# A change to a kernel

A Trainium2 kernel in raw Bass. Each change is traced through the code before it is run; then its result is given, and at the end why.

## The inputs

From the reference program:

~~~python
D_MODEL = 1024
BATCH = 1
SEQ = 256
DEPTH = 2
HEAD_DIM = 64
DIFF_HEADS = 4
DIFF_VDIM = 2 * HEAD_DIM
SB_HEADS = 8
DIFF_WIDTH = DIFF_HEADS * DIFF_VDIM
SB_WIDTH = SB_HEADS * HEAD_DIM
MIX_WIDTH = DIFF_WIDTH + SB_WIDTH
DIFF_QK = DIFF_HEADS * 2 * HEAD_DIM
SB_QK = SB_HEADS * HEAD_DIM
IN_WIDTH = 2 * DIFF_QK + DIFF_WIDTH + 2 * SB_QK + SB_WIDTH
Q_BLOCK = 128
PEER_HEADS = 8
N_KEYS = 128
N_EXPERTS = N_KEYS * N_KEYS
PEER_TOPK = 16
HALF_Q = 128
QUERY_DIM = 2 * HALF_Q
TOKEN_CHUNK = 128
DEEPNORM_ALPHA = (2.0 * DEPTH) ** 0.25
DEEPNORM_BETA = (8.0 * DEPTH) ** -0.25
LN_EPS = 1e-5
RMS_EPS = 1e-5
DH = 64
QBLK = 128
NSA_HEADS = 8
NSA_GROUPS = 2
NSA_R = NSA_HEADS // NSA_GROUPS
L_CMP = 32
D_CMP = 16
CMP_HIDDEN = 128
L_SLC = 64
N_SEL = 8
WINDOW = 512
MLA_HEADS = 4
MLA_NOPE = 64
MLA_ROPE = 32
MLA_V = 64
MLA_Q_LORA = 384
MLA_KV_LORA = 128
ROPE_THETA = 10000.0
FOX_HEADS = 4
XA_HEADS = 4
MEM_LEN = 256
D_FF = 4 * D_MODEL
T5_BUCKETS = 32
T5_MAX_DIST = 128
NEG = -1e30
def setup_inputs(seed=0):
    out = dict(first_inputs(seed))
    for name, value in second_inputs(seed + 1).items():
        if name != "x":
            out[name + "_2"] = value
    return out
def setup_inputs(seed=0):
    import zlib
    import numpy as np
    out = dict(_drawn_inputs(seed))
    spreads = {}
    factors = {'lam_q2': 3.022,
     'subln_g': 4.596,
     'cmp_pe_2': 7.113,
     'mla_q_norm_2': 8.0,
     'mla_kv_norm_2': 8.0}
    for name, (base, spread) in spreads.items():
        noise = np.random.default_rng([zlib.crc32(name.encode()), seed]).standard_normal(out[name].shape)
        drawn = base * np.exp(spread * noise) if base else spread * noise
        out[name] = __import__('jax').numpy.asarray(drawn.astype(out[name].dtype))
    for name, factor in factors.items():
        out[name] = (out[name] * factor).astype(out[name].dtype)
    return out
~~~

## The kernel

This version passes the check below. Parts that the changes do not touch are left out, as marked.

~~~python
import itertools
import math
from contextlib import ExitStack
import numpy as np
import concourse.bass as bass
from concourse import mybir
F32 = mybir.dt.float32
F32R = mybir.dt.float32r
U32 = mybir.dt.uint32
ALU = mybir.AluOpType
ACT = mybir.ActivationFunctionType
AX = mybir.AxisListType
P = 128
SEQ, D = 256, 1024
TT = SEQ // P
KC = D // P
LAYERS = 2
SLOTS = 4
TILE = 2048
NEG = -1e30
ALPHA = (2.0 * LAYERS) ** 0.25
HD = 64
# ... lines 23 to 28 left out
A_EXP = A_WQ + 8
N_EXPERTS = 16384
PAIRS = N_EXPERTS // 256
A_LN2 = A_EXP + 2 * PAIRS
# ... lines 33 to 42 stand in the diff
B_XV = B_MEM + 1
B_LN1 = B_XV + 1
B_XQ = B_LN1 + 1
B_XO = B_XQ + 1
# ... lines 47 to 53 left out
BLK = 16
GATES = SEQ * P // 2
BF16 = mybir.dt.bfloat16
ARENA = GATES + BLK * 512 + 2 * TILE + 2 * KC * SEQ + 2 * (P + 4 * P // 2) * 4
# ... lines 58 to 64 stand in the diff
for _name, _n in [("ident", P), ("flip", P), ("tri", P), ("ones", P), ("iota", P), ("alibi", 4 * 256), ("causal", 256),
                  ("strict", 384), ("negstrict", 384), ("cum", 256), ("rope", 64), ("cmpok", 30), ("bucket", 384),
                  ("eps", 3)]:
    CONST[_name] = slice(_at, _at + _n)
    _at += _n
CONST_COLS = _at
N_CMP = 15
A_LAM, A_SUBG, A_LINI, A_LOUT, A_GB = 0, 256, 257, 258, 260
B_UQ, B_UKV, B_W2, B_PE, B_QN, B_KVN, B_BF, B_GB = 0, 1152, 1664, 1792, 1856, 1859, 1860, 1864
UNITS_A = 8
NSA_U, MLA_U, FOX_U, XA_U = 16, 4, 4, 4
UNITS_B = NSA_U + MLA_U + FOX_U + XA_U
# ... lines 77 to 89 left out
def program(nc, stream, x_in, consts, table, scratch, out):
    ctx = ExitStack()
    with ctx:
# ... lines 93 to 97 left out
        xT = sb("xT", [P, KC, SEQ])
# ... lines 99 to 115 left out
        ps = [ctx.enter_context(nc.psum_tensor(f"ps{i}", [P, 512], F32)) for i in range(8)]
        ident, tri, ones, iota = (cs[:, CONST[n]] for n in ("ident", "tri", "ones", "iota"))
# ... lines 118 to 149 left out
        def chunks(k):
            return slot(k).rearrange("p (c n) -> p c n", c=KC)
        slot_full = [sem(f"slot_full{s}") for s in range(SLOTS)]
        tile_done = sem("tile_done")
# ... lines 154 to 161 left out
        def arrived(eng, block, l, k, i=0):
            base = l * PA if block == 1 else l * PB + LAYERS * PA
            eng.wait_ge(slot_full[k % SLOTS], (base + i + (k // SLOTS + 1)) * 16)
        def finished(eng, block, l, k, i=0):
            base = l * A_TILES if block == 1 else l * B_TILES + LAYERS * A_TILES
            eng.wait_ge(tile_done, base + 4 * i + (k + 2))
# ... lines 168 to 180 left out
        def up_tokens(w, src, bank, n=256):
            for tt in range(TT):
                for c in range(KC):
                    last = nc.tensor.matmul(ps[bank][:, tt * 256:tt * 256 + n], src[:, c, tt * P:(tt + 1) * P],
                                            w[:, c, 0:n], start=(c == 0), stop=(c == KC - 1))
            return last
# ... lines 187 to 194 left out
        def down_by_tokens(tiles, first, ready=None):
# ... lines 196 to 212 left out
            for which in range(len(tiles)):
                some(1, 1, which).then_inc(tile_done, 1)
# ... lines 215 to 224 left out
        def norm_read(pe, n):
            pe.wait_ge(ln_x, n * TT + TT)
            pe.sem_inc(tile_done, 1)
# ... lines 228 to 237 left out
        def act_turned(act, m, tt, first, last, which=None):
            for c in range(first, last):
                if c % 4 == 0:
                    act.wait_ge(xt_mm, m * 4 + (2 * tt + c // 4 + 1))
                to, src = xT[:, c, tt * P:(tt + 1) * P], ps[4 + 2 * tt + c // 4][:, c % 4 * P:(c % 4 + 1) * P]
# ... lines 243 to 248 left out
        def act_norm(act, n, which, other=None):
# ... lines 250 to 309 left out
        def pe_units(pe, base, units, scores, values, fill=None, lead=None, banks=None):
            def score(u):
                if u >= 2 and banks is None:
                    pe.wait_ge(sm_max, base + (u - 1))
                bank = ps[4 + u % 2 if banks is None else banks[u]]
                out = bank[:, :].rearrange("p (m k) -> p m k", m=2)[:, :, 0:units[u]["keys"]]
                scores(units[u], out).then_inc(sc_mm, 1)
            def turn(u):
                pe.wait_ge(sm_p, base + (u + 1))
                if u >= 1:
                    pe.wait_ge(pt_ev, base + u)
                for m in range(units[u]["turned"]):
                    for kt in range(units[u]["keys"] // P):
                        last = nc.tensor.transpose(ps[6][:, (2 * m + kt) * P:(2 * m + kt + 1) * P],
                                                   E[:, u % 2, m, kt * P:(kt + 1) * P], ident)
                last.then_inc(pt_mm, 1)
            for u in range(2 if banks is None else len(units)):
                score(u)
            if lead is not None:
                lead()
            for u in range(len(units)):
                turn(u)
                if u + 2 < len(units) and banks is None:
                    score(u + 2)
                if fill is not None:
                    fill(u, 0)
                pe.wait_ge(pt_ev, base + (u + 1))
                for m in range(2):
                    last = values(units[u], m, PT[:, u % 2, m, :, :])
                last.then_inc(pv_mm, 1)
                if fill is not None:
                    fill(u, 1)
        def act_units(act, base, units, fill_out=None, after=None, banks=None):
            def exps(u):
# ... lines 344 to 347 left out
                for m in range(2):
                    raw = S[:, u % 2, m, 0:klen] if banks is None else ps[banks[u]][:, m * 256:m * 256 + klen]
# ... lines 350 to 353 left out
            for u in range(len(units)):
# ... lines 355 to 362 left out
                nc.scalar.activation(PT[:, u % 2, 0:maps, 0:n, :],
                                     ps[6][:, :].rearrange("p (m k q) -> p m k q", m=2, k=2)[:, 0:maps, 0:n, :],
                                     ACT.Copy).then_inc(pt_ev, 1)
                if after is not None:
                    after(u)
        def dve_units(dve, step, base, units, scale_probs, after=None, banks=None):
            def bias(u):
# ... lines 370 to 374 left out
                raw = ps[4 + u % 2 if banks is None else banks[u]][:, :]\
                    .rearrange("p (m k) -> p m k", m=2)[:, :, 0:klen]
                if banks is not None:
                    nc.vector.tensor_reduce(negmax[:, u % 2, :], raw, AX.X, ALU.max, negate=True).then_inc(sm_max, 1)
# ... lines 379 to 410 left out
        S = room(1024).rearrange("p (u m k) -> p u m k", u=2, m=2)
# ... lines 412 to 468 left out
        hi_ready, lo_ready, xh_ready, xl_ready = sem("hi_ready"), sem("lo_ready"), sem("xh_ready"), sem("xl_ready")
# ... lines 470 to 507 left out
        def pe_up(pe, k, s, g, i, j, between=None):
            pe.wait_ge(lo_ready, 2 * s + 8 * i + (2 * j + 2))
# ... lines 510 to 520 left out
            ins.then_inc(tile_done, 1)
# ... lines 522 to 526 left out
        def pe_down_block(pe, k, s, g, first, last):
            def add(i, j, opens=False):
                pe.wait_ge(lo_ready, 2 * s + 8 * i + (2 * j + 2))
# ... lines 530 to 534 left out
                ins.then_inc(tile_done, 1)
# ... lines 536 to 544 left out
            def add_last_two(i):
                pe.wait_ge(lo_ready, 2 * s + 8 * i + 6)
# ... lines 547 to 550 left out
                pe.wait_ge(lo_ready, 2 * s + 8 * i + 8)
# ... lines 552 to 556 left out
                for half in range(2):
                    ins = products(2, 1, 1, half)
                    if half:
                        ins.then_inc(tile_done, 1)
# ... lines 561 to 564 left out
                ins.then_inc(tile_done, 1)
# ... lines 566 to 575 left out
        def pe_project(pe, kind, k, s, j, bank):
            pe.wait_ge(lo_ready, 2 * s + (2 * j + 2))
# ... lines 578 to 591 left out
        def act_high_half(act, k, j, hf):
            n = slice(1024 * hf, 1024 * hf + 1024)
            nc.scalar.activation(tile_h[:, j % 2, n], slot(k + j)[:, n], ACT.Copy).then_inc(hi_ready, 1)
        def dve_low_half(dve, k, s, j, hf):
            n = slice(1024 * hf, 1024 * hf + 1024)
            dve.wait_ge(hi_ready, 2 * s + (2 * j + hf + 1))
            nc.vector.tensor_tensor(low_of(k + j)[:, n], slot(k + j)[:, n], tile_h[:, j % 2, n].bitcast(F32),
                                    ALU.subtract).then_inc(lo_ready, 1)
        def act_high(act, block, l, k, i, j, free=False):
# ... lines 601 to 603 left out
            for hf in range(2):
                n = slice(1024 * hf, 1024 * hf + 1024)
                nc.scalar.activation(tile_h[:, j % 2, n], slot(k + j)[:, n], ACT.Copy).then_inc(hi_ready, 1)
# ... lines 607 to 623 left out
        def act_down_block(act, block, l, k, g, func, between=None, begun=False):
            def part(i, first):
                for j in range(4):
# ... lines 627 to 631 left out
                    nc.scalar.activation(w_hl[j % 2][:, 0, :], hbuf[:, bass.ds(4 * i + j, 1), :].rearrange("p o n -> p (o n)"),
                                         ACT.Copy).then_inc(wh_ready, 1)
# ... lines 634 to 638 left out
        def dve_low(dve, k, s, i, j):
            for hf in range(2):
                n = slice(1024 * hf, 1024 * hf + 1024)
                dve.wait_ge(hi_ready, 2 * s + 8 * i + (2 * j + hf + 1))
                nc.vector.tensor_tensor(low_of(k + j)[:, n], slot(k + j)[:, n], tile_h[:, j % 2, n].bitcast(F32),
                                        ALU.subtract).then_inc(lo_ready, 1)
# ... lines 645 to 669 left out
        def act_split_x(act):
            nc.scalar.activation(x_h[:, :, :], xT[:, :, :], ACT.Copy).then_inc(xh_ready, 1)
# ... lines 672 to 675 left out
        def pe_early(pe, l, n, bank):
# ... lines 677 to 686 left out
            last.then_inc(tile_done, 1)
        def act_early_high(act, l, n):
# ... lines 689 to 692 left out
            for hf in range(2):
                part = slice(1024 * hf, 1024 * hf + 1024)
                nc.scalar.activation(early_h[n % 3][:, part], slot(k)[:, part], ACT.Copy).then_inc(eh_ready, 1)
        def pool_early_lows(pool, l):
            for n in range(AHEAD):
                k = early_tile(n)
                for hf in range(2):
                    part = slice(1024 * hf, 1024 * hf + 1024)
                    pool.wait_ge(eh_ready, l * (2 * AHEAD) + (2 * n + hf + 1))
# ... lines 702 to 710 left out
        def pe_block1(pe, l):
            def small_and_norm_read():
                norm_read(pe, 2 * l)
                pe.wait_ge(small_read, l + 1)
                pe.sem_inc(tile_done, 1)
            arrived(pe, 1, l, A_PROJ)
            up_as_turned(pe, 2 * l, chunks(A_PROJ), 4, small_and_norm_read).then_inc(tile_done, 1)
            pe.wait_ge(xl_ready, 2 * l + 1)
            for j in range(1, 6):
                if 2 <= j < 4:
                    pe.wait_ge(proj_ev, l * 12 + (j - 1))
                pe_project(pe, "features" if j < 4 else "tokens", A_PROJ, l * SPLIT_A - 1, j,
                           first_bank(j)).then_inc(tile_done, 1)
# ... lines 724 to 731 left out
            def proj_run(at, end):
                for n, m in (divmod(a, 16) for a in range(at, end)):
# ... lines 734 to 736 left out
                    if m % 8 == 0:
                        pe.wait_ge(lo_ready, 2 * (l * SPLIT_A - 1) + (2 * j + m // 8 + 1))
# ... lines 739 to 745 left out
                    if m == 15:
                        last.then_inc(tile_done, 1)
# ... lines 748 to 789 left out
            for j in range(2):
                arrived(pe, 1, l, A_PROJ + 10 + j)
                pe.wait_ge(o_copied, l * TT + (j + 1))
                up_tokens(chunks(A_PROJ + 10 + j), xT, j).then_inc(tile_done, 1)
# ... lines 794 to 803 left out
            for h in range(8):
# ... lines 805 to 807 left out
                if h % 4 == 3:
                    last.then_inc(tile_done, 1)
# ... lines 810 to 818 left out
            def norm_and_keys_read():
                norm_read(pe, 2 * l + 1)
                pe.wait_ge(keys_ready, l + 1)
                pe.sem_inc(tile_done, 1)
# ... lines 823 to 833 left out
            for h in range(8):
# ... lines 835 to 840 left out
                else:
# ... lines 842 to 844 left out
                    up.then_inc(tile_done, 1)
# ... lines 846 to 852 left out
            def early_up(j):
# ... lines 854 to 856 left out
                else:
                    arrived(pe, 1, l, A_EXP + j)
                    up_features(chunks(A_EXP + j), xT, 4 + j % 2).then_inc(tile_done, 1)
# ... lines 860 to 878 left out
            for j in range(EARLY, BLK):
# ... lines 880 to 882 left out
                for m in range(16):
# ... lines 884 to 886 left out
                    fb, c = divmod(m, KC)
                    last = nc.tensor.matmul(ps[4 + j % 2][:, fb * SEQ:(fb + 1) * SEQ], w[:, c, fb * P:(fb + 1) * P],
                                            xT[:, c, :], start=(c == 0), stop=(c == KC - 1))
                last.then_inc(tile_done, 1)
# ... lines 891 to 902 left out
        def act_block1(act, l):
# ... lines 904 to 908 left out
            def proj_out(j, bank):
                finished(act, 1, l, A_PROJ + j)
                src = ps[bank][:, :].rearrange("p (a n) -> p a n", a=2)
                n = j % 6
                if 2 <= j < 4:
                    act.wait_ge(pad_ready, l + 1)
                    keys_out(kpad, 2 * (j - 2), src).then_inc(proj_ev, 1)
                elif n < 4:
                    to = 8 * (j // 6) + 2 * n
                    scale = HD ** -0.5 if n < 2 else 1.0
                    nc.scalar.activation(qk[:, to:to + 2, :], src, ACT.Copy, scale=scale).then_inc(proj_ev, 1)
                else:
                    c = 512 * (j // 6) + (n - 4) * 256
                    nc.scalar.activation(vt[:, :, c:c + 256], src, ACT.Copy).then_inc(proj_ev, 1)
# ... lines 923 to 940 left out
            for tt in range(TT):
                nc.scalar.activation(O[:, tt, :], ps[tt][:, :], ACT.Copy).then_inc(o_copied, 1)
# ... lines 943 to 946 left out
            def sb_out(pair):
                act.wait_ge(z_pv, l * 8 + (2 * pair + 2))
                nc.scalar.activation(mixT[:, 4 + pair, :], ps[6 + pair % 2][:, 0:SEQ], ACT.Copy).then_inc(z_out, 1)
# ... lines 950 to 978 left out
            nc.scalar.activation(keys, slot(A_KEYS), ACT.Copy).then_inc(keys_ready, 1)
            act_norm(act, l * 2, 0)
            def queries_out(h):
                finished(act, 1, l, A_WQ + h)
                nc.scalar.activation(q2[:, 2 * h:2 * h + 2, :], ps[4 + h % 2][:, :].rearrange("p (a n) -> p a n", a=2),
                                     ACT.Copy).then_inc(wq_ev, 1)
            def scores_out(h):
                act.wait_ge(key_mm, l * 8 + (h + 1))
                nc.scalar.activation(sc[:, :, 2 * h:2 * h + 2, :],
                                     ps[6 + h % 2][:, :].rearrange("p (t s n) -> p t s n", t=TT, s=2),
                                     ACT.Copy).then_inc(key_ev, 1)
# ... lines 990 to 1007 left out
            for tt in range(TT):
                act.wait_ge(sel_mm, l * TT + (tt + 1))
                nc.scalar.activation(selT[:, 0:3, tt * P:(tt + 1) * P, :],
                                     ps[tt][:, 0:3 * P].rearrange("p (s t) -> p s t", s=3).unsqueeze(3)
                                     .to_broadcast([P, 3, P, 2]), ACT.Copy).then_inc(sel_ev, 1)
            act_apply(act, 1, l, A_EXP, (EARLY - 1) // 4, (EARLY - 1) % 4, ACT.Gelu)
            def gate_out(base, n, at, b):
                act.wait_ge(hot_mm, base + n + (b + 3))
                nc.scalar.activation(arena[:, bass.ds(at, 512)], ps[6 + b][:, :], ACT.Copy).then_inc(gate_ev, 1)
            base = l * (2 * GROUPS)
            for j in range(EARLY, BLK):
                first, end = groups_ahead(16 * (j - EARLY)), groups_ahead(16 * (j - EARLY) + 16)
# ... lines 1020 to 1039 left out
        def dve_block1(dve, l):
# ... lines 1041 to 1049 left out
            dve.sem_inc(small_read, 1)
# ... lines 1051 to 1237 left out
        nq = room(4 * SEQ).rearrange("p (b n) -> p b n", b=4)
# ... lines 1239 to 1260 left out
        hid = room(64).rearrange("p (s n) -> p s n", s=2)
        kcT = room(32)
        vc = room(2 * HD)
# ... lines 1264 to 1285 left out
        b_ev, b_rms, b_root, b_scaled, c_mm, c_ev = (
            sem(n) for n in ("b_ev", "b_rms", "b_root", "b_scaled", "c_mm", "c_ev"))
        q_mm, kv_mm, kv_ev, mla_ready, mt_mm, mt_ev = (
            sem(n) for n in ("q_mm", "kv_mm", "kv_ev", "mla_ready", "mt_mm", "mt_ev"))
        xb_ready, hid_act, kc_mm, kc_ev = sem("xb_ready"), sem("hid_act"), sem("kc_mm"), sem("kc_ev")
# ... lines 1291 to 1301 left out
        CN = [7, 15]
# ... lines 1303 to 1313 left out
        mix_units = []
        for pair in range(4):
            for qt in range(TT):
                for kind in (1, 2):
                    off = 0 if qt else P
                    mix_units.append(unit(kind, pair, qt, gate=gsig[:, qt, 2 * pair:2 * pair + 2, kind],
                                          table=[T[:, 2 * pair + m, off:256] for m in range(2)]))
        for pair in range(2):
            for qt in range(TT):
                mix_units.append(unit("mla", pair, qt, scale=96 ** -0.5))
        for pair in range(2):
            for qt in range(TT):
# ... lines 1326 to 1331 stand in the diff
            q = slice(qt * P, (qt + 1) * P)
            if kind in (1, 2):
                k = ks if kind == 1 else kw
                return nc.tensor.matmul(out, nq[:, pair, q], k[:, pair // 2, :, 0:w["keys"]], start=True, stop=True)
# ... lines 1336 to 1343 left out
            nc.tensor.matmul(out, fq[:, pair, q], fk[:, pair, :, 0:w["keys"]], start=True, stop=False,
                             skip_group_check=True)
            for m in range(2):
# ... lines 1347 to 1349 left out
                if qt:
                    last = nc.tensor.matmul(out[:, m, P:SEQ], lfb[:, 1, h, :], cum[:, 0:P], start=False, stop=True,
                                            skip_group_check=True)
            return last
        def b_values(w, m, pt):
            kind, pair, qt = w["kind"], w["pair"], w["qt"]
            part = slice(64 * m, 64 * m + 64)
            col = qt * P
# ... lines 1358 to 1360 left out
            elif kind == "mla":
                bank, col, v = pair, col + SEQ, (lambda kt: mv2[:, kt, h, :])
            elif kind == "fox":
                bank, col, v = 2 + pair, col + SEQ, (lambda kt: fv[:, kt, h * HD:(h + 1) * HD])
# ... lines 1365 to 1371 left out
            if kind == 2:
                g = pair // 2
                last = nc.tensor.matmul(out, vc[:, g * HD:(g + 1) * HD], PcT[:, qt, h, :],
                                        start=False, stop=True, skip_group_check=True)
            return last
        def pe_block2(pe, l):
            norm = 2 * LAYERS + 3 * l
            def small_and_norm_read():
                norm_read(pe, norm)
                pe.wait_ge(small_read, LAYERS + l + 1)
                pe.sem_inc(tile_done, 1)
            arrived(pe, 2, l, B_PROJ)
            up_as_turned(pe, norm, chunks(B_PROJ), 4, small_and_norm_read).then_inc(tile_done, 1)
            pe.wait_ge(xl_ready, 2 * LAYERS + 2 * l + 1)
            for j in range(1, 11):
                if j >= 4:
# ... lines 1388 to 1398 stand in the diff
                w = slot(B_CMP + j).rearrange("p (l n) -> p l n", l=16)
                for i in range(16):
# ... lines 1401 to 1407 stand in the diff
                    last = nc.tensor.transpose(ps[tt][:, c * P:(c + 1) * P], cqkv[:, tt, c * P:(c + 1) * P], ident)
                last.then_inc(c_mm, 1)
            pe.wait_ge(hid_act, l * 2 + 2)
            for half in range(2):
# ... lines 1412 to 1418 stand in the diff
            lf = flf.rearrange("p (t h) -> p t h", t=TT)
# ... lines 1420 to 1425 stand in the diff
                t = slice(tt * P, (tt + 1) * P)
                for c in range(3):
                    last = nc.tensor.matmul(ps[2 + tt][:, 0:384], cT[:, c, t], w_uq[:, c, :], start=(c == 0),
# ... lines 1429 to 1456 stand in the diff
            def gate_run(at, count):
                for n, m in (divmod(a, 16) for a in range(at, at + count)):
                    c, fb = divmod(m, 2)
# ... lines 1460 to 1466 stand in the diff
                                     skip_group_check=True)
                    nc.tensor.matmul(out, wh[:, c, part], x_l[:, c, :], start=False, stop=False, skip_group_check=True)
# ... lines 1469 to 1481 stand in the diff
                k = B_BR + i
                arrived(pe, 2, l, k)
                if i >= 2:
                    pe.wait_ge(br_used, l * 4 + (i - 1))
                w = chunks(k)
                for b, cc in enumerate(((0, 2, 4, 6), (1, 3), (5, 7))):
                    for fb in range(2):
                        for n, c in enumerate(cc):
                            last = nc.tensor.matmul(ps[4 * (i % 2) + b][:, fb * SEQ:(fb + 1) * SEQ],
                                                    w[:, c, fb * P:(fb + 1) * P],
                                                    oT[:, c, :], start=(n == 0), stop=(n == len(cc) - 1))
                last.then_inc(tile_done, 1)
            pe.wait_ge(br_used, l * 4 + 3)
            for j in range(2):
                arrived(pe, 2, l, B_MIX + j)
                down(slot(B_MIX + j), lambda i, tt: merged[:, 2 * j + i, tt * P:(tt + 1) * P], j == 0,
                     False).then_inc(tile_done, 1)
# ... lines 1499 to 1505 left out
            up_features(chunks(B_XK), chunks(B_MEM), 7).then_inc(tile_done, 1)
            pe_turn_x(pe, norm, [0])
            arrived(pe, 2, l, B_XV)
            up_tokens(chunks(B_XV), chunks(B_MEM), 0).then_inc(tile_done, 2)
# ... lines 1510 to 1512 left out
            up_as_turned(pe, norm + 1, chunks(B_XQ), 4, lambda: norm_read(pe, norm + 1)).then_inc(tile_done, 1)
# ... lines 1514 to 1522 left out
            up_as_turned(pe, norm + 2, chunks(B_MLP), 4, lambda: norm_read(pe, norm + 2)).then_inc(tile_done, 1)
# ... lines 1524 to 1531 left out
        done_b = LAYERS * UNITS_A
        def act_block2(act, l):
            dests = [nq[:, 0:2, :], nq[:, 2:4, :], kvc, ks, kw, fq, fk, vsw, fv, cqkv[:, :, 0:256], cqkv[:, :, 256:512],
# ... lines 1535 to 1537 left out
            act_split_x(act)
            act_high(act, 2, l, B_PROJ, 0, 1, free=True)
            for j in range(12):
                if j + 2 < 11:
# ... lines 1542 to 1548 stand in the diff
                    continue
                nc.scalar.activation(dests[j], src, ACT.Copy, scale=HD ** -0.5 if j in (0, 1, 5) else 1.0)\
                    .then_inc(b_ev, 1)
            act.wait_ge(b_ev, l * 12 + 12)
# ... lines 1553 to 1564 left out
            finished(act, 2, l, B_CMP + 1)
            for s in range(2):
                nc.scalar.activation(hid[:, s, 0:2 * N_CMP], ps[4][:, 2 * N_CMP * s:2 * N_CMP * (s + 1)],
                                     ACT.Gelu_apprx_tanh)\
# ... lines 1569 to 1580 stand in the diff
                act.wait_ge(kv_mm, l * 2 + (tt + 1))
                kv = ps[4 + tt][:, :].rearrange("p (h n) -> p h n", h=4)
                nc.scalar.activation(mk[:, tt, :, 0:HD], kv[:, :, 0:HD], ACT.Copy)
                nc.scalar.activation(mv2[:, tt, :, :], kv[:, :, HD:2 * HD], ACT.Copy).then_inc(kv_ev, 1)
            for tt in range(TT):
                act.wait_ge(cs_max, l * 2 + (tt + 1))
                s = cS[:, tt, :, 0:CN[tt]]
                nc.scalar.activation(s, s, ACT.Exp).then_inc(cs_exp, 1)
            for tt in range(TT):
# ... lines 1590 to 1602 stand in the diff
                nc.scalar.activation(sig[:, n // 3, n % 3, :], ps[7][:, :], ACT.Copy).then_inc(fill_ev, 1)
            def heads_out(b):
                act.wait_ge(pv_mm, done_b + l * UNITS_B + (20, 20, 22, 24)[b])
# ... lines 1606 to 1620 stand in the diff
            heads_out(3)
            gate_out(11)
            act.wait_ge(fill_ev, l * 12 + 12)
            for i in range(4):
                nc.scalar.activation(sig[:, i, :, :], sig[:, i, :, :], ACT.Sigmoid).then_inc(sig_ready, 1)
            norm = 2 * LAYERS + 3 * l
            def memory_out(i):
                finished(act, 2, l, (B_XK, B_XV)[i])
                src = ps[(7, 0)[i]][:, :].rearrange("p (a n) -> p a n", a=2)
                if i == 0:
                    act.wait_ge(pad_ready, LAYERS + 2 * l + 2)
                out = keys_out(xk, 0, src) if i == 0 else nc.scalar.activation(xv, src, ACT.Copy)
# ... lines 1633 to 1635 left out
            nc.scalar.activation(xq, ps[4][:, :].rearrange("p (a n) -> p a n", a=2), ACT.Copy,
                                 scale=HD ** -0.5).then_inc(x_ev, 1)
            act_units(act, done_b + l * UNITS_B + len(mix_units), mem_units, banks=MEM_BANKS)
            act.wait_ge(pv_mm, done_b + (l + 1) * UNITS_B)
            for b in range(2):
                nc.scalar.activation(xo[:, b, :], ps[b][:, 0:SEQ], ACT.Copy).then_inc(xo_ev, 1)
# ... lines 1642 to 1647 left out
        def dve_block2(dve, l):
# ... lines 1649 to 1656 left out
            dve.wait_ge(b_ev, l * 12 + 3)
            for g in range(2):
                for part in range(2):
                    for s in range(2):
                        rows = slice(HD * s, HD * s + HD)
                        src = kvc[rows, g, 16 * part:16 * part + 16 * N_CMP].rearrange("p (n l) -> p l n", l=16)
# ... lines 1663 to 1669 left out
            dve.wait_ge(b_ev, l * 12 + 12)
# ... lines 1671 to 1695 left out
            for tt in range(TT):
                q = mq[:, tt, :, :]
                dve.wait_ge(q_mm, l * 2 + (tt + 1))
                raw = ps[2 + tt][:, 0:384].rearrange("p (h n) -> p h n", h=4)
# ... lines 1700 to 1713 left out
                nc.vector.tensor_tensor(q[:, :, HD:HD + 16], rt[:, 0, :, :], rt[:, 1, :, :], ALU.subtract)
                nc.vector.tensor_tensor(q[:, :, HD + 16:HD + 32], rt[:, 2, :, :], rt[:, 3, :, :], ALU.add)
# ... lines 1716 to 1718 left out
                nc.vector.tensor_copy(mk[:, tt, :, HD:96], rk[:, tt, :].unsqueeze(1).to_broadcast([P, 4, 32]))\
                    .then_inc(mla_ready, 1)
            for tt in range(TT):
                n = CN[tt]
                first = 31 if tt else 159
# ... lines 1724 to 1730 stand in the diff
                step.after(nc.vector.tensor_reduce(cmax[:, tt, :], s, AX.X, ALU.max))
                nc.vector.tensor_tensor(s, s, cmax[:, tt, :].unsqueeze(2).to_broadcast([P, 8, n]), ALU.subtract)\
                    .then_inc(cs_max, 1)
            dve.wait_ge(g_sig, l + 1)
            for tt in range(TT):
                n = CN[tt]
# ... lines 1737 to 1740 left out
                step.after(nc.vector.tensor_tensor(csum[:, tt, :], csum[:, tt, :], gsig[:, tt, :, 0], ALU.mult))
                step.after(nc.vector.tensor_tensor(s, s, csum[:, tt, :].unsqueeze(2).to_broadcast([P, 8, n]), ALU.mult))
                nc.vector.tensor_tensor(s, s, cmpok[:, tt, 0:n].unsqueeze(1).to_broadcast([P, 8, n]), ALU.mult)\
# ... lines 1744 to 1756 stand in the diff
            for i in range(4):
                finished(dve, 2, l, B_BR + i)
                dve.wait_ge(sig_ready, l * 4 + (i + 1))
# ... lines 1760 to 1767 left out
            dve_units(dve, step, done_b + l * UNITS_B + len(mix_units), mem_units, plain_scale, banks=MEM_BANKS)
            dve_norm(dve, step, norm + 1, 2, l, B_LN2, B_XO)
            dve_split_x(dve, 2 * LAYERS + 2 * l + 1)
            g, s = LAYERS * PAIRS + l * MLP_PAIRS, LAYERS * SPLIT_A + l * SPLIT_B - 1 + PROJ_B + GATE_B
# ... lines 1772 to 1784 left out
        def _(sp):
# ... lines 1786 to 1790 left out
            with sp.Fori(1, ALL_TILES // SLOTS) as g:
                for s in range(SLOTS):
                    sp.wait_ge(tile_done, 4 * g + (s - 2))
# ... lines 1794 to 1800 left out
        def _(pool):
# ... lines 1802 to 1809 left out
            pool.wait_ge(tile_done, (LAYERS - 1) * A_TILES + (A_EXP + 7 * BLK + 1))
            pool.dma_start(band_in.rearrange("p (h k) -> p h k", h=8), band).then_inc(t_in, 16)
            for l in range(LAYERS):
# ... lines 1813 to 1821 left out
                pool.wait_ge(pv_mm, done_b + l * UNITS_B + len(mix_units))
                clear(xk).then_inc(pad_ready, 1)
        @block.scalar
        def _(act):
            act.sem_inc(u_act, 2)
            act.sem_inc(gate_ev, 2)
            act.wait_ge(t_mm, 1)
            nc.scalar.activation(bd[0:8, :], ps[0][0:8, 0:384], ACT.Copy).then_inc(t_ev, 1)
# ... lines 1830 to 1836 left out
        def _(dve):
            dve.wait_ge(loaded, 48)
            dve.sem_inc(ln_x, TT)
# ... lines 1840 to 1852 left out
        def _(pe):
            pe.sem_inc(hot_mm, 2)
# ... lines 1855 to 1892 left out
    for tt in range(TT):
# ... lines 1894 to 1905 left out
def up_tiles(w):
    n = w.shape[1] // 256
    return w.reshape(KC, P, n, 256).transpose(2, 1, 0, 3).reshape(n, P, TILE)
# ... lines 1909 to 1919 left out
def lay_out(v):
    s = np.zeros((ALL_TILES, P, TILE), np.float32)
    for l in range(LAYERS):
# ... lines 1923 to 1942 left out
        small[:, B_UQ:B_UKV] = v["mla_w_uq_2"][l].reshape(3, P, 384).transpose(1, 0, 2).reshape(P, 1152)
        small[:, B_UKV:B_W2] = v["mla_w_ukv_2"][l]
        small[:, B_W2:B_PE] = v["cmp_w2_2"][l].transpose(1, 0, 2).reshape(P, 128)
        small[:, B_PE:B_PE + 32] = v["cmp_pe_2"][l].transpose(0, 2, 1).reshape(P, 32)
        small[:, B_QN:B_KVN] = v["mla_q_norm_2"][l].reshape(3, P).T
        small[:, B_KVN] = v["mla_kv_norm_2"][l]
        small[:, B_BF:B_BF + 4] = v["fox_b_f_2"][l][None, :]
        small[:, B_GB:B_GB + 6 * KC] = np.concatenate([norm_columns(v["ln_g_2"][l, n], v["ln_b_2"][l, n])
                                                       for n in range(3)], 1)
        w = v["w_in_2"][l]
        sizes = (512, 128, 128, 128, 128, 128, 128, 24, 384, 128, 32, 256, 256, 256, 4)
# ... lines 1954 to 1966 stand in the diff
        t[B_MIX:B_XK] = down_tiles(v["w_mix_out_2"][l])
        for n, k in enumerate((B_LN1, B_LN2, B_LN3)):
            t[k] = norm_tile(v["ln_g_2"][l, n], v["ln_b_2"][l, n])
        t[B_XQ] = up_tiles(v["xa_w_q_2"][l])[0]
        t[B_MEM] = up_tiles(np.ascontiguousarray(v["mem_2"][0].T))[0]
        t[B_XK], t[B_XV] = up_tiles(v["xa_w_kv_2"][l])
        t[B_XO] = down_tiles(v["xa_w_o_2"][l])[0]
        blocked(t[B_MLP:B_LN3], up_tiles(v["mlp_w_up_2"][l]), down_tiles(v["mlp_w_down_2"][l]))
    return s
def kernel(**inputs):
    import concourse.bacc as bacc
    from concourse.bass_utils import run_bass_kernel_spmd
    v = {n: np.asarray(a) for n, a in inputs.items()}
# ... lines 1980 to 1992 left out
~~~

## The check

Each version is built for the chip and then run in the instruction-level simulator with its race detector on. The run must end, and the outputs must be finite and agree with the reference within bounds. A version can fail by a data race, a semaphore race, a deadlock, NaN or inf, wrong values, a read of memory that it has not written, or a refusal by the build. The simulator fills memory that was never written with NaN and refuses most reads of bytes that still belong to an earlier tile. The race detector takes semaphore waits and drains, with what follows from them, as order. Queue order serves between TensorE's matmuls and transposes, except in the row-tile case below; on another engine it does not order a compute instruction's write after an earlier compute instruction's read, whatever the distance. It also counts as data races, when nothing orders them, two engines on one PSUM bank and 32-partition quadrant, reads included; two matmuls from different row tiles of one tiling mode into one bank and quadrant; and two Pool instructions in which different Q7 cores both read or both write the same 16 partitions, the cores being counted from each operand's start partition. A wait on an engine's compute instruction covers its earlier compute instructions. Most reads of SBUF or PSUM bytes last written under another tensor's name are refused, padding included.

## Change 1, to the kernel above

~~~diff
--- before.py
+++ after.py
@@ -33,10 +33,10 @@
 A_TILES = A_LN2 + 1
 B_SMALL = 0
 B_PROJ = 1
-B_PAD = B_PROJ + 12
-B_CMP = B_PAD + 1
+B_CMP = B_PROJ + 12
 B_GATE = B_CMP + 2
-B_BR = B_GATE + 12
+B_PAD = B_GATE + 12
+B_BR = B_PAD + 1
 B_MIX = B_BR + 4
 B_XK = B_MIX + 4
 B_MEM = B_XK + 1
@@ -58,7 +58,7 @@
 EARLY = 10
 PROJ_A, PROJ_B = 9, 10
 SPLIT_A = PROJ_A + 2 * PAIRS - BLK
-GATE_B = 12
+GATE_B = 11
 SPLIT_B = PROJ_B + GATE_B + 2 * MLP_PAIRS - 1
 CONST = {}
 _at = 0
@@ -1326,6 +1326,8 @@
                 mix_units.append(unit("fox", pair, qt, minus=[negcum[:, qt, 2 * pair + m:2 * pair + m + 1]
                                                               for m in range(2)]))
         MEM_BANKS = [4, 5, 2, 3]
+        CMP_BANKS = [6, 0]
+        TURNED_CMP = [[6, 0], [1, 2]]
         mem_units = [unit("mem", pair, qt, keys=SEQ, table=None) for pair in range(2) for qt in range(TT)]
         def b_scores(w, out):
             kind, pair, qt = w["kind"], w["pair"], w["qt"]
@@ -1388,11 +1390,18 @@
                     pe.wait_ge(b_ev, l * 12 + (j - 3))
                 pe_project(pe, "features" if j < 7 else "tokens", B_PROJ, LAYERS * SPLIT_A + l * SPLIT_B - 1, j, 4 + j % 4).then_inc(tile_done, 1)
             arrived(pe, 2, l, B_PROJ + 11)
-            pe.wait_ge(b_ev, l * 12 + 8)
-            up_tokens(chunks(B_PROJ + 11), xT, 7, 64).then_inc(tile_done, 1)
-            pe.wait_ge(b_ev, l * 12 + 12)
-            arrived(pe, 2, l, B_PAD)
-            pe.sem_inc(tile_done, 1)
+            up_tokens(chunks(B_PROJ + 11), xT, 0, 64).then_inc(tile_done, 1)
+            def gate_plain(first, count):
+                if first == 0:
+                    arrived(pe, 2, l, B_GATE)
+                w = chunks(B_GATE)
+                for m in range(first, first + count):
+                    c, fb = divmod(m, 2)
+                    last = nc.tensor.matmul(ps[7][:, fb * SEQ:(fb + 1) * SEQ], w[:, c, fb * P:(fb + 1) * P], xT[:, c, :],
+                                            start=(m == 0), stop=(c == KC - 1), skip_group_check=True)
+                    if m == 15:
+                        last.then_inc(tile_done, 1)
+            pe.wait_ge(b_ev, l * 12 + 9)
             pe.wait_ge(xb_ready, l + 1)
             for j in range(2):
                 arrived(pe, 2, l, B_CMP + j)
@@ -1401,7 +1410,12 @@
                     last = nc.tensor.matmul(ps[4][:, 0:4 * N_CMP], w[:, i, :],
                                             xb[:, 16 * j + i, :, :, 0:N_CMP].rearrange("p s g n -> p (s g) n"),
                                             start=(i == 0 and j == 0), stop=(i == 15 and j == 1))
-                last.then_inc(tile_done, 1)
+                    if j == 1 and i % 4 == 3:
+                        if i == 15:
+                            last.then_inc(tile_done, 1)
+                        gate_plain(i // 4, 1)
+                if j == 0:
+                    last.then_inc(tile_done, 1)
             pe.wait_ge(b_scaled, l + 1)
             for tt in range(TT):
                 for c in range(4):
@@ -1412,7 +1426,7 @@
                 nc.tensor.matmul(ps[6][64 * half:64 * half + 64, 0:2 * N_CMP], w_2[:, 0, :], hid[:, 0, 0:2 * N_CMP],
                                  start=True, stop=True)
             for g in range(2):
-                last = nc.tensor.matmul(ps[7][0:N_CMP, g * HD:(g + 1) * HD], hid[:, 1, g * N_CMP:(g + 1) * N_CMP],
+                last = nc.tensor.matmul(ps[6][0:N_CMP, P + g * HD:P + (g + 1) * HD], hid[:, 1, g * N_CMP:(g + 1) * N_CMP],
                                         w_2[:, 1, :], start=True, stop=True)
             last.then_inc(kc_mm, 1)
             pe.wait_ge(f_ready, l + 1)
@@ -1420,6 +1434,7 @@
             nc.tensor.matmul(ps[3][:, 0:4], cum[:, 0:P], lf[:, 0, :], start=True, stop=True)
             nc.tensor.matmul(ps[3][:, 4:8], cum[:, P:SEQ], lf[:, 0, :], start=True, stop=False)
             nc.tensor.matmul(ps[3][:, 4:8], cum[:, 0:P], lf[:, 1, :], start=False, stop=True).then_inc(f_mm, 1)
+            gate_plain(4, 2)
             pe.wait_ge(f_cum, l + 1)
             for tt in range(TT):
                 pe.wait_ge(c_ev, l * 2 + (tt + 1))
@@ -1429,28 +1444,34 @@
                                             stop=(c == 2))
                 last.then_inc(q_mm, 1)
                 nc.tensor.matmul(ps[4 + tt][:, :], cT[:, 3, t], w_ukv, start=True, stop=True).then_inc(kv_mm, 1)
+            gate_plain(6, 2)
             pe.wait_ge(kc_ev, l * 2 + 2)
             for tt in range(TT):
                 for h in range(8):
                     part = slice(64 * (h % 2), 64 * (h % 2) + 64)
                     g = h // 4
                     col = 64 * tt + h // 2 * 16
-                    last = nc.tensor.matmul(ps[6 + h % 2][:, col:col + N_CMP], nq[part, h // 2, tt * P:(tt + 1) * P],
+                    last = nc.tensor.matmul(ps[CMP_BANKS[h % 2]][:, col:col + N_CMP], nq[part, h // 2, tt * P:(tt + 1) * P],
                                             kcT[part, g * N_CMP:(g + 1) * N_CMP], start=True, stop=True)
                 last.then_inc(cs_mm, 1)
+            gate_plain(8, 2)
             for tt in range(TT):
                 pe.wait_ge(mla_ready, l * 2 + (tt + 1))
                 for j, src in enumerate((mq, mk)):
                     for h in range(4):
-                        last = nc.tensor.transpose(ps[2 * j + tt][0:96, h * P:(h + 1) * P], src[:, tt, h, :], ident)
+                        last = nc.tensor.transpose(ps[2 + 2 * j + tt][0:96, h * P:(h + 1) * P], src[:, tt, h, :], ident)
                     last.then_inc(mt_mm, 1)
+            gate_plain(10, 3)
             for tt in range(TT):
                 pe.wait_ge(cs_p, l * 2 + (tt + 1))
                 for g in range(2):
+                    if TURNED_CMP[tt][g] == 2:
+                        pe.wait_ge(mt_ev, l * 4 + 1)
                     for h in range(4):
-                        last = nc.tensor.transpose(ps[4 + 2 * tt + g][0:CN[tt], h * P:(h + 1) * P],
+                        last = nc.tensor.transpose(ps[TURNED_CMP[tt][g]][0:CN[tt], h * P:(h + 1) * P],
                                                    cS[:, tt, 4 * g + h, 0:CN[tt]], ident)
                     last.then_inc(ct_mm, 1)
+                gate_plain(13 + tt, 1 + tt)
             pe.wait_ge(mt_ev, l * 4 + 4)
             pe.wait_ge(ct_ev, l * 4 + 4)
             gs = LAYERS * SPLIT_A + l * SPLIT_B + PROJ_B
@@ -1460,7 +1481,7 @@
                     if m == 0 and n:
                         pe.wait_ge(fill_ev, l * 12 + n)
                     if m % 8 == 0:
-                        pe.wait_ge(lo_ready, 2 * gs + (2 * n + m // 8 + 1))
+                        pe.wait_ge(lo_ready, 2 * gs + (2 * (n - 1) + m // 8 + 1))
                     wh, wl = tile_chunks(tile_h[:, n % 2, :]), tile_chunks(low_of(B_GATE + n))
                     part, out = slice(fb * P, (fb + 1) * P), ps[7][:, fb * SEQ:(fb + 1) * SEQ]
                     nc.tensor.matmul(out, wh[:, c, part], x_h[:, c, :], start=(m == 0), stop=False,
@@ -1469,13 +1490,16 @@
                     last = nc.tensor.matmul(out, wl[:, c, part], x_h[:, c, :], start=False, stop=(c == KC - 1),
                                             skip_group_check=True)
                     if m == 15:
-                        last.then_inc(tile_done, 1)
+                        last.then_inc(tile_done, 2 if n == 11 else 1)
             def gate_piece(u, part):
-                if u < 20:
-                    gate_run(16 + 8 * u + 4 * part, 4)
+                if u < 17:
+                    gate_run(24 + 8 * u + 4 * part, 4)
+                elif u < 20:
+                    gate_run(160 + 5 * (u - 17) + 2 * part, 2 + part * (1 + u // 19))
                 else:
                     gate_run(176 + 3 * (u - 20) + part, 1 + part)
-            pe_units(pe, done_b + l * UNITS_B, mix_units, b_scores, b_values, gate_piece, lambda: gate_run(0, 16))
+            pe_units(pe, done_b + l * UNITS_B, mix_units, b_scores, b_values, gate_piece, lambda: gate_run(16, 8))
+            arrived(pe, 2, l, B_PAD)
             gate_run(188, 4)
             pe.wait_ge(ob_ev, l * 4 + 4)
             for i in range(4):
@@ -1542,7 +1566,7 @@
                     act_high(act, 2, l, B_PROJ, 0, j + 2)
                 finished(act, 2, l, B_PROJ + j)
                 n = 64 if j == 11 else 256
-                src = ps[4 + j % 4][:, :].rearrange("p (a n) -> p a n", a=2)[:, :, 0:n]
+                src = ps[4 + j % 4 if j < 11 else 0][:, :].rearrange("p (a n) -> p a n", a=2)[:, :, 0:n]
                 if j in (3, 4, 6):
                     act.wait_ge(pad_ready, LAYERS + 2 * l + 1)
                     keys_out(dests[j], 0, src).then_inc(b_ev, 1)
@@ -1569,12 +1593,12 @@
                     .then_inc(hid_act, 1)
             act.wait_ge(kc_mm, l + 1)
             nc.scalar.activation(kcT[:, 0:2 * N_CMP], ps[6][:, 0:2 * N_CMP], ACT.Copy).then_inc(kc_ev, 1)
-            nc.scalar.activation(vc[0:N_CMP, :], ps[7][0:N_CMP, 0:P], ACT.Copy).then_inc(kc_ev, 1)
+            nc.scalar.activation(vc[0:N_CMP, :], ps[6][0:N_CMP, P:2 * P], ACT.Copy).then_inc(kc_ev, 1)
             def gate_high(q):
                 n, hf = divmod(q, 2)
                 if hf == 0:
-                    arrived(act, 2, l, B_GATE + n)
-                act_high_half(act, B_GATE, n, hf)
+                    arrived(act, 2, l, B_GATE + 1 + n)
+                act_high_half(act, B_GATE, n + 1, hf)
             gate_high(0)
             gate_high(1)
             for tt in range(TT):
@@ -1590,13 +1614,13 @@
                 for j, dst in enumerate((mqT, mkT)):
                     act.wait_ge(mt_mm, l * 4 + (2 * tt + j + 1))
                     nc.scalar.activation(dst[0:96, :, tt * P:(tt + 1) * P],
-                                         ps[2 * j + tt][0:96, :].rearrange("p (h q) -> p h q", h=4), ACT.Copy)\
+                                         ps[2 + 2 * j + tt][0:96, :].rearrange("p (h q) -> p h q", h=4), ACT.Copy)\
                         .then_inc(mt_ev, 1)
             for tt in range(TT):
                 for g in range(2):
                     act.wait_ge(ct_mm, l * 4 + (2 * tt + g + 1))
                     nc.scalar.activation(PcT[0:CN[tt], tt, 4 * g:4 * g + 4, :],
-                                         ps[4 + 2 * tt + g][0:CN[tt], :].rearrange("p (h q) -> p h q", h=4),
+                                         ps[TURNED_CMP[tt][g]][0:CN[tt], :].rearrange("p (h q) -> p h q", h=4),
                                          ACT.Copy).then_inc(ct_ev, 1)
             def gate_out(n):
                 finished(act, 2, l, B_GATE + n)
@@ -1606,15 +1630,14 @@
                 nc.scalar.activation(oT[:, 2 * b:2 * b + 2, :], ps[b][:, :].rearrange("p (a n) -> p a n", a=2),
                                      ACT.Copy).then_inc(ob_ev, 1)
             def between_units(u):
-                if u <= 20 and u % 2 == 0:
-                    gate_out(u // 2)
+                if u <= 17 and u % 2 == 1 or u == 20:
+                    gate_out((u + 1) // 2)
                 if u >= 21:
                     heads_out(u - 21)
             def high_after(u):
-                if u == 0:
-                    gate_high(4)
-                if u <= 18:
-                    gate_high(u + 5)
+                if u <= 17:
+                    gate_high(u + 4)
+            gate_out(0)
             gate_high(2)
             gate_high(3)
             act_units(act, done_b + l * UNITS_B, mix_units, between_units, high_after)
@@ -1724,7 +1747,7 @@
                 s = cS[:, tt, :, 0:n]
                 dve.wait_ge(cs_mm, l * 2 + 2)
                 for odd in range(2):
-                    raw = ps[6 + odd][:, 64 * tt:64 * tt + 64].rearrange("p (h n) -> p h n", h=4)
+                    raw = ps[CMP_BANKS[odd]][:, 64 * tt:64 * tt + 64].rearrange("p (h n) -> p h n", h=4)
                     last = nc.vector.tensor_tensor(s[:, odd:8:2, :], raw[:, :, 0:n],
                                                    T[:, odd:8:2, first:first + 16 * (n - 1) + 1:16], ALU.add)
                 step.after(last)
@@ -1744,13 +1767,12 @@
                     .then_inc(cs_p, 1)
             gs = LAYERS * SPLIT_A + l * SPLIT_B + PROJ_B
             def gate_low(q):
-                dve_low_half(dve, B_GATE, gs, q // 2, q % 2)
+                dve_low_half(dve, B_GATE, gs - 1, q // 2 + 1, q % 2)
             def low_after(u):
-                if u <= 1:
-                    gate_low(2 * u + 2)
-                    gate_low(2 * u + 3)
-                elif u <= 19:
-                    gate_low(u + 4)
+                if u == 0:
+                    gate_low(2)
+                if u <= 18:
+                    gate_low(u + 3)
             gate_low(0)
             gate_low(1)
             dve_units(dve, step, done_b + l * UNITS_B, mix_units, plain_scale, low_after)
@@ -1954,13 +1976,13 @@
         at = np.cumsum((0,) + sizes)
         nq, kc, vc, ks, vs, kw, vw, ng, cq, ckv, kr, fq, fk, fv, ff = (w[:, a:a + n] for a, n in zip(at, sizes))
         g0, g1 = slice(0, 64), slice(64, 128)
-        t[B_PROJ:B_PAD] = up_tiles(np.concatenate(
+        t[B_PROJ:B_CMP] = up_tiles(np.concatenate(
             [nq, kc[:, g0], vc[:, g0], kc[:, g1], vc[:, g1], ks[:, g0], ks[:, g0], ks[:, g1], ks[:, g1],
              kw[:, g0], kw[:, g0], kw[:, g1], kw[:, g1], fq, fk, vs, vw, fv, cq, ckv, kr, ng, ff,
              np.zeros((D, 196), np.float32)], 1))
         w1 = v["cmp_w1_2"][l].reshape(2, 2, 16, HD, P)
         t[B_CMP:B_GATE] = w1.transpose(1, 0, 3, 2, 4).reshape(2, P, TILE)
-        t[B_GATE:B_BR] = up_tiles(v["w_gate_2"][l]).reshape(3, 4, P, TILE).transpose(1, 0, 2, 3).reshape(12, P, TILE)
+        t[B_GATE:B_PAD] = up_tiles(v["w_gate_2"][l]).reshape(3, 4, P, TILE).transpose(1, 0, 2, 3).reshape(12, P, TILE)
         a, b, c = v["w_br_nsa_2"][l], v["w_br_mla_2"][l], v["w_br_fox_2"][l]
         rows = [x[P * i:P * (i + 1)] for x, i in ((a, 0), (b, 0), (a, 1), (b, 1), (a, 2), (c, 0), (a, 3), (c, 1))]
         t[B_BR:B_MIX] = up_tiles(np.concatenate(rows, 0))
~~~

### Trace

1. Hunks in order.
 - Constants: B_CMP 14→13, B_GATE 16→15, B_PAD 13→27, B_BR stays 28; GATE_B 12→11.
 - New lists CMP_BANKS [6,0] and TURNED_CMP [[6,0],[1,2]].
 - PE: projection 11 moves from bank 7 to bank 0; `gate_plain` sends gate tile 0 through plain fp32 matmuls into bank 7; the waits `b_ev` 8 and 12 become 9; the pad's sem_inc goes.
 - PE: cmp loop increments; vc product into bank 6 columns 128:256; scores in banks 6/0; MLA transposes in 2..5; probability transposes in 6,0,1,2.
 - PE: the gate schedule starts at product 16; `lo_ready` is offset by n-1; gate 11 adds 2 to tile_done.
 - ACT: matching sources, `gate_high` shifted by one tile, gate_out(0) before the units, new unit schedule.
 - DVE: score banks, `gate_low` shifted, new schedule.
 - lay_out: slices follow the constants.

2. Tile numbering. Done order on PE is 0..12, cmp 13 and 14, gates 15..26, pad 27, BR 28. `finished` needs k+2. After cmp 1 the count is 15 plus the starting 1 = 16, and k=14 asks for 16. The increment sits on i=15 of j=1, before gate_plain(3,1), so `ps[4]` is complete. Gate 11 (k=26) asks for 28; the +2 moves 27 to 29, which also releases pad 27. `arrived(pe, 2, l, B_PAD)` precedes products 188..191, so the pad slot cannot be released before its load. That load needs tile 23 done, long past. Closed.

3. gate_plain coverage: 0,1,2,3 in the cmp loop, then (4,2), (6,2), (8,2), (10,3), (13,1), (14,2), giving 0..15 once each. m=0 starts and clears bank 7's bits; m=1 (fb 1) finds clear bits and overwrites, the skill page "PSUM" rule for one start per bank. m=15 gives tile_done. Does anything else write bank 7 meanwhile? The vc product, scores and transposes all left it. No.

4. Is bank 7 free at m=0? Projections use 4+j%4: j=7 held bank 7, j=8 bank 4. `pe.wait_ge(b_ev, l * 12 + 9)` covers the copies of j=0..8, so banks 7 and 4 are both drained. ACT may still read banks 5, 6 and 0 for j=9,10,11; PE touches only 4 and 7 until `b_scaled`. The b_scaled chain lies past the printed waits `b_ev, l * 12 + 12`; its own line is left out. Transposes into bank 0 follow it.

5. Could projection 11 hit an older reader of bank 0? In layer 1 the preceding down-product results are consumed in the norm, and `norm_read` waits `ln_x` during projection 0, before projection 11; in layer 0 the last reader is DVE's add into `T`, which comes ahead of the `xl_ready` that PE waits for before projection 1. The ACT source becomes bank 0 for j=11 by the conditional expression, columns 0:64 of each half, as written.

6. Bank 6 holds kc in columns 0:30 and vc in 128:256, rows 0:15. A start clears only bits, not the kc data, and nothing accumulates there. PE reuses bank 6 for scores after `kc_ev` l*2+2, after both copies. Bank 0 scores follow `c_ev` for both tt, so cT's copies are done. Even heads (rows 0:64) go to bank 6 and odd heads (rows 64:128) to bank 0, so different row tiles never share a bank.

7. MLA transposes: bank 2+tt for mq overwrites q products; DVE read them before `mla_ready`. Bank 4+tt for mk overwrites the kv product, read by ACT. Does mla_ready cover those reads? The DVE lines 1716 to 1718 are left out. PE reads ACT's part of mk behind mla_ready alone, and the first increment following ACT's mk copy is kv_ev on the mv2 copy. A path ordering the mk data must thus pass kv_ev or a later ACT increment, which covers both reads of bank 4+tt. This rests on that passing dependency. Bank 3's forget products were read before `f_cum`.

8. Probability transposes: `cs_p` 1 is issued in DVE's second loop, after its first loop read banks 6 and 0 for both tt. So banks 6 and 0 are free. Bank 1 was drained by c_ev 2. Bank 2 waits `mt_ev` l*4+1, which is the copy of tt=0, j=0, exactly bank 2. Units begin after mt_ev 4 and ct_ev 4, freeing 0..6.

9. Split counts. First gate half: hi value 2(gs-1)+2·1+0+1 = 2gs+1; PE for n=1 waits 2gs+1. Last: n=11, second half, 2gs+22; eleven tiles give 22 halves. SPLIT_B carries GATE_B=11, so later bases agree.

10. Unit schedule on PE: lead does 16..23; u=0 24..31; u=16 152..159. u=17: 160-161, 162-164; u=18: 165-166, 167-169; u=19: 170-171, 172-175. u=20..23: 176..187, then 188..191. No gap or repeat. gate_out: 0 before the units, n=(u+1)//2 at u=1..17, 10 at u=20, 11 at the end: 12 fill_ev. Gate 1 finishes in fill(0,1) and its copy is at u=1, before fill(1,0) asks fill_ev 2. Gate 9 ends at u=16, copied at 17. Gate 10 ends at 19, copied at 20; gate 11 asks 11. No cycle.

11. Is tile_h overwritten early? gate_high(4) after unit 0 writes tile_h[1] first half for gate 3, with gate 1 the earlier user. Gate 1's first half is m 0..7, in the lead; ACT has passed `pt_mm` for unit 0, issued after the lead, and the skill page "TensorE: Matmul & The Clock Gate" states matmuls complete in order. In general half u+4 needs half u, done in fill(u-1) before turn(u). At u=17 half 17 ended in fill(16). DVE's reads of tile_h come before lo_ready, which PE waited. gate_high(0..3) follow projections 9 and 10, already finished for ACT.

12. Is low_of overwritten, or starved? gate_low(q) waits hi_ready of q, inheriting that PE finished half q-4. Low u+3 needs high u+3, issued after unit u-1; low 2 and 3 need highs placed before the units. PE fill(u) needs at most low u+1, offered from u=2 after unit u-2; low 2, for fill(1), is offered after unit 0, and low 1 before the units. Gate tile 18+u/2 needs tile 14+u/2 done; u=0 needs cmp tile 14. No hang.

13. gate_plain reads xT and slot 15%4=3 later than before. The slot holds until m=15. xT is its own `sb`, rewritten at the next norm. sig's placement is left out; gate_out(0) writes it after the ct copies. lay_out sends 12 tiles to 15:27, and the pad stays zero.

14. The forecast is a pass. The riskiest new access is the mk transpose into banks 4 and 5 behind mla_ready, closed through kv_ev on `mv2`; the tile_h rewrite is closed by pt_mm order. The residue is left-out placement of sig and the DVE wait.

Verdict before the run: it passes the check (chance of passing: 85 in 100).

### Result

The version passed the check. It also gave the right result on a Trainium2 chip.

## Why change 1 passed

A near version failed with a semaphore race:

~~~text
SemaphoreRace: SP (I-23488) waits for semaphore $104 tile_done >= 340, which can be met by PE (I-19858) (incremented it to 340) and also by PE (I-19860) (incremented it to 341): on hardware the wait may pass after either.
~~~

From that version to this one:

~~~diff
--- before.py
+++ after.py
@@ -1491,5 +1491,5 @@
                                             skip_group_check=True)
                     if m == 15:
-                        last.then_inc(tile_done, 1)
+                        last.then_inc(tile_done, 2 if n == 11 else 1)
             def gate_piece(u, part):
                 if u < 17:
@@ -1500,7 +1500,6 @@
                     gate_run(176 + 3 * (u - 20) + part, 1 + part)
             pe_units(pe, done_b + l * UNITS_B, mix_units, b_scores, b_values, gate_piece, lambda: gate_run(16, 8))
+            arrived(pe, 2, l, B_PAD)
             gate_run(188, 4)
-            arrived(pe, 2, l, B_PAD)
-            pe.sem_inc(tile_done, 1)
             pe.wait_ge(ob_ev, l * 4 + 4)
             for i in range(4):
~~~

The easiest break is how the moved pad is released. The pad is now tile 27, directly behind gate tile 11, and no compute instruction reads it, so its count must come from elsewhere.

In the near version, gate 11's last matmul added 1, then `arrived(pe, 2, l, B_PAD)` and `pe.sem_inc(tile_done, 1)` followed. That wait is on `slot_full`, so it does not order the matmul's completion. The message names two PE increments, to 340 and to 341, either of which can meet SP's `tile_done >= 340`. They are likely the matmul and the bare increment.

The skill page "PSUM" gives the chip rule: a sequencer instruction waits only for earlier ones to be dispatched, so its increment may fire while the matmul is in flight. SP could then reload gate 11's slot early (not run).

Here `last.then_inc(tile_done, 2 if n == 11 else 1)` takes the count from base+27 to base+29 in one completion, and `arrived` before `gate_run(188, 4)` ensures the pad has landed before its slot is released. In the kernel before the change, the bare pad increment stood behind `pe.wait_ge(b_ev, l * 12 + 12)`, which follows ACT's copy of projection 11 and so that projection's own increment.

The trace in hindsight. The forecast was right. Step 2 comes nearest to the cause: it recounts 27 to 29 and sees that the pad's arrival precedes its release. It treats this as numbering and slot reuse, and does not ask why one matmul carries both counts, or that a separate increment could overtake it. Step 14 ranks the `mk` transposes as riskiest instead. Steps 4, 7 and 13 lean on left-out lines: the `b_scaled` chain, the DVE wait before `mla_ready`, and where `sig` lies. The result settles those doubts for the simulator's checks, and the chip run gave the right result too. The recounts of products, `lo_ready` and `gate_out` in steps 3, 9 and 10 hold.

To carry over. When a tile that is only counted is moved next to a tile ended by a matmul, check that its `tile_done` increment rides on that matmul or a later one, or follows a wait or an explicit drain that implies its completion; also check that its arrival is waited for before the release.
